# A change to a kernel

A Trainium2 kernel in Tile for eight cores. Each change is traced through the code before it is run; then its result is given, and at the end why.

## The inputs

From the reference program:

~~~python
D_MODEL = 1024
BATCH = 1
SEQ = 1024
DEPTH = 2
N_A_LAYERS = DEPTH // 2
N_B_LAYERS = DEPTH - N_A_LAYERS
CHUNK = 128
A_WIDTH = 2 * D_MODEL
A_GROUPS = 8
A_GROUP_CH = A_WIDTH // A_GROUPS
HEAD_DIM = 64
N_Q_HEADS = D_MODEL // HEAD_DIM
N_KV_HEADS = 4
Q_PER_KV = N_Q_HEADS // N_KV_HEADS
B_WIDTH = N_Q_HEADS * HEAD_DIM
KV_WIDTH = N_KV_HEADS * HEAD_DIM
WINDOW = 128
BLOCK = 128
EPS = 1e-6
kernel_name = "yoco_gmlp_swa_sink_hybrid"
_drawn_inputs = setup_float32
def setup_float32(seed: int = 0) -> dict:
    key = jax.random.key(0)
    ks = jax.random.split(key, 20)
    f32 = jnp.float32
    nrm = lambda k, shape, scale: jax.random.normal(k, shape, f32) * scale
    x = jax.random.normal(ks[0], (BATCH, SEQ, D_MODEL), f32)
    a_w_in = nrm(ks[1], (N_A_LAYERS, D_MODEL, 3 * A_WIDTH), D_MODEL ** -0.5)
    a_ln_g = 1.0 + nrm(ks[2], (N_A_LAYERS, A_WIDTH), 0.05)
    a_ln_b = nrm(ks[3], (N_A_LAYERS, A_WIDTH), 0.02)
    a_w_s = nrm(ks[4], (N_A_LAYERS, A_GROUPS, CHUNK, CHUNK), CHUNK ** -0.5)
    a_b_s = 1.0 + nrm(ks[5], (N_A_LAYERS, A_GROUPS, CHUNK), 0.1)
    a_w_out = nrm(ks[6], (N_A_LAYERS, A_WIDTH, D_MODEL), A_WIDTH ** -0.5)
    a_pre_g = 1.0 + nrm(ks[7], (N_A_LAYERS, D_MODEL), 0.05)
    a_post_g = 1.0 + nrm(ks[8], (N_A_LAYERS, D_MODEL), 0.05)
    kv_norm_g = 1.0 + nrm(ks[9], (D_MODEL,), 0.05)
    w_k = nrm(ks[10], (D_MODEL, KV_WIDTH), D_MODEL ** -0.5)
    w_v = nrm(ks[11], (D_MODEL, KV_WIDTH), D_MODEL ** -0.5)
    b_w_in = nrm(ks[12], (N_B_LAYERS, D_MODEL, 2 * B_WIDTH), D_MODEL ** -0.5)
    b_sinks = nrm(ks[13], (N_B_LAYERS, N_Q_HEADS), 0.5)
    b_w_out = nrm(ks[14], (N_B_LAYERS, B_WIDTH, D_MODEL), B_WIDTH ** -0.5)
    b_pre_g = 1.0 + nrm(ks[15], (N_B_LAYERS, D_MODEL), 0.05)
    b_post_g = 1.0 + nrm(ks[16], (N_B_LAYERS, D_MODEL), 0.05)
    return {"x": x, "a_w_in": a_w_in, "a_ln_g": a_ln_g, "a_ln_b": a_ln_b, "a_w_s": a_w_s,
            "a_b_s": a_b_s, "a_w_out": a_w_out, "a_pre_g": a_pre_g, "a_post_g": a_post_g,
            "kv_norm_g": kv_norm_g, "w_k": w_k, "w_v": w_v, "b_w_in": b_w_in, "b_sinks": b_sinks,
            "b_w_out": b_w_out, "b_pre_g": b_pre_g, "b_post_g": b_post_g}
def setup_float32(seed=0):
    import zlib
    import numpy as np
    out = dict(_drawn_inputs(seed))
    spreads = {}
    factors = {'a_ln_b': 5.672}
    for name, (base, spread) in spreads.items():
        noise = np.random.default_rng([zlib.crc32(name.encode()), seed]).standard_normal(out[name].shape)
        drawn = base * np.exp(spread * noise) if base else spread * noise
        out[name] = __import__('jax').numpy.asarray(drawn.astype(out[name].dtype))
    for name, factor in factors.items():
        out[name] = (out[name] * factor).astype(out[name].dtype)
    return out
def setup_inputs():
    return {k: jnp.asarray(v).astype(jnp.bfloat16) for k, v in setup_float32(0).items()}
~~~

## The kernel

This version passes the check below. Parts that the changes do not touch are left out, as marked.

~~~python
from contextlib import ExitStack
import numpy as np
import ml_dtypes
import concourse.bass as bass
from concourse import mybir
from concourse.libnrt import (
    PhysicalAddress,
    get_dma_mask_from_physical,
    logical_to_physical_core_id,
)
AF = mybir.ActivationFunctionType
ALU = mybir.AluOpType
AX = mybir.AxisListType
BF = mybir.dt.bfloat16
F32 = mybir.dt.float32
I16 = mybir.dt.int16
PE = mybir.EngineType.PE
POOL = mybir.EngineType.Pool
DVE = mybir.EngineType.DVE
ACT = mybir.EngineType.Activation
P = 128
D = 1024
KT = 8
EPS = 1e-6
DEPTH = 4
NH = 16
SLOPES = [2.0 ** (-8.0 * (h + 1) / NH) for h in range(NH)]
BIG = 1.0e30
ARRIVAL = (1, 2, 4, 5, 6, 3, 7)
def input_shard_spec():
    return {}
# ... lines 32 to 34 left out
    ident = (t == c).astype(np.float32)
# ... lines 36 to 48 left out
def kernel(tc, ins, outs):
# ... lines 50 to 58 left out
    half = nc.sync.snap(pid % 2, min_val=0, max_val=1)
# ... lines 60 to 69 left out
    ):
        pb_cm = tc.psum_pool(name="pb", bufs=4)
        pb = pb_cm.__enter__()
        st_peer = sp.tile([P, 4], F32, name="st_peer")
        y_recv = sp.tile([P, D], BF, name="y_recv")
        k_prev = sp.tile([P, 256], BF, name="k_prev")
        v_prev = sp.tile([P, 256], BF, name="v_prev")
        gath = [
            [sp.tile([P, 512], BF, name=f"gath{i}{c}") for c in range(2)] for i in range(1, 8)
# ... lines 79 to 84 left out
        ) as cc:
# ... lines 86 to 127 left out
            def n_eng(a, b):
                return 16 if (a // 4) == (b // 4) else 8
            x_all = x_d[0]
            def rows_of(idx):
                return x_all[bass.ds(idx * P, P), :]
            x_own = sp.tile([P, D], BF, name="x_own")
            x_peer = sp.tile([P, D], BF, name="x_peer")
            base = sp.tile([P, 3 * P], BF, name="base")
            nc.scalar.dma_start(out=base[:], in_=base_d[:, :])
            gr = sp.tile([32, P], BF, name="gr")
            nc.scalar.dma_start(
                out=gr[0:8, :], in_=ins["a_pre_g"][0].rearrange("(k p) -> k p", p=P)
            )
            big = []
            def ld(out, in_):
                inst = nc.sync.dma_start(out=out, in_=in_)
                ins_ = inst.ins
                if len(big) >= DEPTH:
                    tc.add_manual_dep(
# ... lines 147 to 154 left out
            wv = wp.tile([P, KT, D], BF, tag="w0", name="wv")
            wu = wp.tile([P, KT, D], BF, tag="w1", name="wu")
            wz = wp.tile([P, KT, D], BF, tag="w2", name="wz")
            w_in_k = w_in_d[0].rearrange("(k p) n -> p k n", p=P)
            def ld_v(k):
                nc.sync.dma_start(
                    out=wv[:, k, :],
                    in_=w_in_k[:, k, bass.ds(half * D + 2 * D, D)],
                )
            nc.sync.dma_start(out=x_own[:], in_=rows_of(pid))
            ld_v(0)
            nc.sync.dma_start(out=x_peer[:], in_=rows_of(peer))
            for k in range(1, 5):
                ld_v(k)
            nc.sync.dma_start(
                out=gr[16:24, :], in_=ins["kv_norm_g"].rearrange("(k p) -> k p", p=P)
            )
            nc.sync.dma_start(
                out=gr[24:32, :], in_=ins["b_pre_g"][0].rearrange("(k p) -> k p", p=P)
            )
            nc.sync.dma_start(
                out=gr[8:16, :],
                in_=ins["a_ln_g"][0, bass.ds(half * D, D)].rearrange("(k p) -> k p", p=P),
            )
            ws = sp.tile([P, 4, P], BF, name="ws")
            brow = sp.tile([2, D], BF, name="brow")
            trow = sp.tile([2, 512], BF, name="trow")
            nc.gpsimd.memset(brow[:], 1.0)
            rows = sp.tile([P, 4], F32, name="rows")
            nc.sync.dma_start(out=rows[:], in_=rows_d[:, :])
            nc.sync.dma_start(out=brow[0:1, :], in_=ins["a_ln_b"][:, bass.ds(half * D, D)])
            nc.sync.dma_start(
                out=trow[1:2, :],
                in_=ins["a_b_s"][0, bass.ds(half * 4, 4)].rearrange("(o g) t -> o (g t)", o=1),
            )
            nc.sync.dma_start(
                out=ws[:],
                in_=ins["a_w_s"][0, bass.ds(half * 4, 4)].rearrange("g t s -> t g s"),
            )
            for k in range(5, KT):
                ld_v(k)
            def ld_u(f):
                ld(
                    wu[:, :, bass.ts(f, 256)],
                    w_in_k[:, :, bass.ds(half * D + f * 256, 256)],
                )
            def ld_z(f):
                ld(
                    wz[:, :, bass.ts(f, 256)],
                    w_in_k[:, :, bass.ds(half * D + 4 * D + f * 256, 256)],
                )
            for f in range(4):
                ld_u(f)
                ld_z(f)
            wo = wp.tile([P, KT, D], BF, name="wo")
            wo_d = ins["a_w_out"][0]
            for f in range(KT):
                ld(wo[:, f, :], wo_d[bass.ds(half * D + f * P, P), :])
            gpa = sp.tile([P, D], BF, name="gpa")
            gpb = sp.tile([P, D], BF, name="gpb")
            ld(gpa[:], ins["a_post_g"][0].partition_broadcast(P))
            ld(gpb[:], ins["b_post_g"][0].partition_broadcast(P))
            wkv = wp.tile([P, KT, 512], BF, name="wkv")
            wk_k = ins["w_k"].rearrange("(k p) n -> p k n", p=P)
            wv_k = ins["w_v"].rearrange("(k p) n -> p k n", p=P)
            for q in range(2):
                ks = slice(4 * q, 4 * q + 4)
                ld(wkv[:, ks, 0:256], wk_k[:, ks, :])
                ld(wkv[:, ks, 256:512], wv_k[:, ks, :])
            dist = sp.tile([P, P], BF, name="dist")
            sink = sp.tile([P, NH], BF, name="sink")
            nc.sync.dma_start(
                out=dist[:],
                in_=dist_d[bass.ds(notzero, 1)].rearrange("o p n -> (o p) n"),
            )
            nc.sync.dma_start(out=sink[:], in_=ins["b_sinks"][0].partition_broadcast(P))
            wq = wp.tile([P, KT, D], BF, tag="w0", name="wq")
            wzb = wp.tile([P, KT, D], BF, tag="w1", name="wzb")
            b_in_k = ins["b_w_in"][0].rearrange("(k p) n -> p k n", p=P)
            for c in range(2):
                for w, o in ((wq, 0), (wzb, D)):
                    for q in range(4):
                        ks = slice(2 * q, 2 * q + 2)
                        ld(
                            w[:, ks, bass.ts(c, 512)],
                            b_in_k[:, ks, bass.ds(o + c * 512, 512)],
                        )
            wob = wp.tile([P, KT, D], BF, tag="w2", name="wob")
            wob_k = ins["b_w_out"][0].rearrange("(k p) n -> p k n", p=P)
            def ld_wob(after):
                for k in range(KT):
                    first = nc.sync.dma_start(out=wob[:, k, :], in_=wob_k[:, k, :])
                    if k == 0:
                        tc.add_manual_dep(
                            first.ins,
                            after.name,
                            mybir.DependencyInfo(
                                mybir.DependencyClass.Sync, mybir.DependencyReason.DATA
                            ),
                            reason="leave the queues to the exchange",
                        )
            ident = base[:, 0:P]
            triu = base[:, P : 2 * P]
            prevm = base[:, 2 * P : 3 * P]
            neghalf = sp.tile([P, 2], F32, name="neghalf")
            nc.gpsimd.memset(neghalf[:], -0.5)
            ones_f = sp.tile([P, P], F32, name="ones_f")
            nc.gpsimd.memset(ones_f[:], 1.0)
            ones_b = sp.tile([P, 1], BF, name="ones_b")
            nc.gpsimd.memset(ones_b[:], 1.0)
            order = tc.manual_schedule(engines={PE, DVE, ACT, POOL})
            order.__enter__()
            ident_f = sp.tile([P, P], F32, name="ident_f")
            tiny = sp.tile([P, 4], F32, name="tiny")
            warm = sp.tile([P, 512], BF, name="warm")
            nc.vector.memset(warm[:], 0.0)
            nc.vector.memset(tiny[:], 0.0)
            nc.scalar.activation(tiny[:, 0:1], tiny[:, 1:2], AF.Gelu_apprx_tanh)
            def keep_warm(ps, n, cols=512):
                for _ in range(n):
                    nc.tensor.matmul(
                        ps,
                        warm[:, 0:P],
                        warm[:, 0:cols],
                        start=True,
                        stop=True,
                        skip_group_check=True,
                    )
            wm = pb.tile([P, 512], F32, tag="b", name="wm")
            keep_warm(wm[:], 7)
            gains = sp.tile([P, 32], F32, name="gains")
            gps = pb.tile([P, 32], BF, tag="b", name="gps")
            nc.tensor.transpose(gps[:, 0:8], gr[0:8, :], ident[0:8, 0:8])
            nc.vector.tensor_copy(gains[:, 0:8], gps[:, 0:8])
            nc.vector.tensor_copy(ident_f[:], ident)
            ssx = sp.tile([P, 2], F32, name="ssx")
            rstd_x = sp.tile([P, 2], F32, name="rstd_x")
            msx = sp.tile([P, 2], F32, name="msx")
            xTg = sp.tile([P, KT, 2, P], BF, tag="xs", name="xTg")
            v_sb = [sp.tile([P, D], BF, name=f"v_sb{i}") for i in range(2)]
            vps = [
                [pa.tile([P, 512], F32, tag="ac"[i], name=f"vps{i}{c}") for c in range(2)]
                for i in range(2)
            ]
            def x_prep(i, xt):
                sq = rp.tile([P, D], BF, tag="sq", name="sq")
                nc.scalar.activation(sq[:], xt[:], AF.Square, accum_out=ssx[:, i : i + 1])
                for q in range(2):
                    xps = pb.tile([P, 4, P], BF, tag="b", name="xps")
                    for k in range(4):
                        nc.tensor.transpose(xps[:, k, :], xt[:, bass.ts(q * 4 + k, P)], ident)
                    nc.vector.tensor_tensor(
                        xTg[:, q * 4 : q * 4 + 4, i, :],
                        xps[:],
                        gains[:, q * 4 : q * 4 + 4].unsqueeze(2).to_broadcast([P, 4, P]),
                        ALU.mult,
                    )
            def v_mm(k, i, c):
                nc.tensor.matmul(
                    vps[i][c][:],
                    xTg[:, k, i, :],
                    wv[:, k, bass.ts(c, 512)],
                    start=(k == 0),
                    stop=(k == KT - 1),
                )
            def v_k(k, i):
                for c in range(2):
                    v_mm(k, i, c)
            x_prep(0, x_own)
            v_k(0, 0)
            x_prep(1, x_peer)
            nc.vector.tensor_scalar(msx[:], ssx[:], 1.0 / D, EPS, ALU.mult, ALU.add)
            nc.gpsimd.tensor_tensor(rstd_x[:], msx[:], neghalf[:], ALU.pow)
            ssxe = sp.tile([P, 1], F32, name="ssxe")
            nc.vector.tensor_copy(ssxe[:], msx[:, 0:1])
            v_k(1, 0)
            v_k(0, 1)
            v_k(1, 1)
            v_k(2, 0)
            v_k(2, 1)
            v_k(3, 0)
            v_k(3, 1)
            rbc = pb.tile([P, 2, P], F32, tag="b", name="rbc")
            for i in range(2):
                dg = rp.tile([P, P], F32, tag="dg", name="dg")
                nc.vector.tensor_scalar_mul(dg[:], ident_f[:], rstd_x[:, i : i + 1])
                nc.tensor.matmul(rbc[:, i, :], ones_f[:], dg[:], start=True, stop=True)
            hT = sp.tile([P, KT, 2, P], BF, tag="hh", name="hT")
            for q in range(4):
                nc.vector.tensor_tensor(
                    hT[:, q * 2 : q * 2 + 2, :, :].rearrange("p k i t -> p k (i t)"),
                    xTg[:, q * 2 : q * 2 + 2, :, :].rearrange("p k i t -> p k (i t)"),
                    rbc[:].rearrange("p i t -> p (i t)").unsqueeze(1).to_broadcast([P, 2, 256]),
                    ALU.mult,
                )
            v_k(4, 0)
            v_k(4, 1)
            gps2 = pb.tile([P, 32], BF, tag="b", name="gps2")
            nc.tensor.transpose(gps2[:, 0:32], gr[0:32, :], ident[0:32, 0:32])
            nc.vector.tensor_copy(gains[:, 8:32], gps2[:, 8:32])
            ghalf = sp.tile([P, 8], F32, name="ghalf")
            nc.vector.tensor_scalar_mul(ghalf[:], gains[:, 8:16], 0.5)
            v_k(5, 0)
            v_k(5, 1)
            wcT = sp.tile([P, 4, P], BF, name="wcT")
            wps = pb.tile([P, 4, P], BF, tag="b", name="wps")
            for g in range(4):
                nc.tensor.transpose(wps[:, g, :], ws[:, g, :], ident)
            nc.vector.tensor_tensor(
                wcT[:], wps[:], triu.unsqueeze(1).to_broadcast([P, 4, P]), ALU.mult
            )
            stats = sp.tile([P, 2, 2, 6], F32, name="stats")
            st_own = sp.tile([P, 4], F32, name="st_own")
            st_send = sp.tile([P, 4], F32, name="st_send")
# ... lines 369 to 372 left out
            for i in range(2):
                for c in range(2):
                    nc.scalar.activation(
                        v_sb[i][:, bass.ts(c, 512)],
                        vps[i][c][:],
                        AF.Gelu_apprx_tanh,
                        scale=rstd_x[:, i : i + 1],
                    )
                    nc.vector.bn_stats(stats[:, i, c, :], v_sb[i][:, bass.ts(c, 512)])
                sti = stats[:, i, :, :].rearrange("p c s -> p (c s)")
                nc.vector.bn_aggr(st_send[:, 2 * (1 - i) : 2 * (1 - i) + 2], sti)
# ... lines 384 to 392 left out
            def uz_mm(w, f2, name):
                ps = pb.tile([P, 2, 256], F32, tag="b", name=name)
                for j in range(2):
                    f = 2 * f2 + j
                    for k in range(KT):
                        nc.tensor.matmul(
                            ps[:, j, :],
                            w[:, k, bass.ts(f, P)],
                            hT[:, k, :, :].rearrange("p i t -> p (i t)"),
                            start=(k == 0),
# ... lines 403 to 405 left out
            def u_part(f2):
                ups = uz_mm(wu, f2, "ups")
                u_sb = rp.tile([P, 2, 256], BF, tag="u_sb", bufs=4, name="u_sb")
                nc.scalar.activation(u_sb[:], ups[:], AF.Gelu_apprx_tanh)
                uzs[f2] = [u_sb]
            def z_part(f2):
                zps = uz_mm(wz, f2, "zps")
                t_sb = rp.tile([P, 2, 256], BF, tag="t_sb", name="t_sb")
                nc.scalar.activation(t_sb[:], zps[:], AF.Tanh, scale=0.5)
                a_sb = rp.tile([P, 2, 256], BF, tag="a_sb", bufs=4, name="a_sb")
                nc.vector.scalar_tensor_tensor(
                    a_sb[:], t_sb[:], 1.0, zps[:], ALU.add, ALU.mult
                )
                uzs[f2].append(a_sb)
            rps = pb.tile([1, 512], F32, tag="b", name="rps")
            nc.tensor.matmul(
                rps[:], ones_b[:], wcT[:].rearrange("p g t -> p (g t)"), start=True, stop=True
            )
            nc.scalar.copy(trow[0:1, :], rps[:])
            u_part(0)
            corr = sp.tile([P, KT, P], F32, tag="cf", name="corr")
            for q in range(2):
                cps = pb.tile([P, 4, P], F32, tag="b", name="cps")
                for j in range(4):
                    f = q * 4 + j
                    nc.tensor.matmul(
                        cps[:, j, :],
                        brow[:, bass.ts(f, P)],
                        trow[:, bass.ts(f // 2, P)],
                        start=True,
                        stop=True,
                    )
                nc.scalar.mul(corr[:, q * 4 : q * 4 + 4, :], cps[:], 0.5)
            z_part(0)
            st_m = sp.tile([P, 2], F32, name="st_m")
            st_d = sp.tile([P, 2], F32, name="st_d")
            st_v = sp.tile([P, 2], F32, name="st_v")
            ln_r = sp.tile([P, 2], F32, name="ln_r")
            ln_b = sp.tile([P, 2], F32, name="ln_b")
            nc.vector.tensor_tensor(st_d[:], st_own[:, 0:4:2], st_peer[:, 0:4:2], ALU.subtract)
            nc.vector.tensor_tensor(st_v[:], st_own[:, 1:4:2], st_peer[:, 1:4:2], ALU.add)
            nc.vector.tensor_tensor(st_d[:], st_d[:], st_d[:], ALU.mult)
            nc.vector.tensor_tensor(st_m[:], st_own[:, 0:4:2], st_peer[:, 0:4:2], ALU.add)
            nc.vector.scalar_tensor_tensor(
                st_v[:], st_d[:], 0.5, st_v[:], ALU.mult, ALU.add
            )
            nc.vector.tensor_scalar(st_v[:], st_v[:], 0.5, EPS, ALU.mult, ALU.add)
            nc.gpsimd.tensor_tensor(ln_r[:], st_v[:], neghalf[:], ALU.pow)
            u_part(1)
            nc.vector.scalar_tensor_tensor(
                ln_b[:], st_m[:], -0.5, ln_r[:], ALU.mult, ALU.mult
            )
            vh = v_sb
            for i in range(2):
                nc.vector.tensor_scalar(
# ... lines 461 to 463 left out
                    ln_b[:, i : i + 1],
                    ALU.mult,
                    ALU.add,
                )
            s_sb = sp.tile([P, KT, 2, P], BF, tag="xs", name="s_sb")
            def spatial(q):
                sps = pa.tile([P, 2, 2, P], F32, tag="a", name="sps")
                for j in range(2):
                    f = 2 * q + j
                    for i in range(2):
                        nc.tensor.matmul(
                            sps[:, j, i, :],
                            vh[i][:, bass.ts(f, P)],
                            wcT[:, q, :],
                            start=True,
                            stop=True,
                        )
                for j in range(2):
                    f = 2 * q + j
                    nc.vector.scalar_tensor_tensor(
                        s_sb[:, f, :, :],
                        sps[:, j, :, :],
                        ghalf[:, f : f + 1],
                        corr[:, f, :].unsqueeze(1).to_broadcast([P, 2, P]),
                        ALU.mult,
                        ALU.add,
                    )
            y_t = [sp.tile([P, KT, P], BF, name=f"y_t{i}") for i in range(2)]
            def us_part(f2):
                us = rp.tile([P, 2, 256], BF, tag="us", name="us")
                nc.vector.tensor_tensor(
                    us[:],
                    uzs[f2][0][:],
                    s_sb[:, 2 * f2 : 2 * f2 + 2, :, :].rearrange("p j i t -> p j (i t)"),
                    ALU.mult,
                )
                uzs[f2].append(us)
            def y_part(f2, i):
                u_sb, a_sb, us = uzs[f2]
                nc.vector.tensor_tensor(
                    y_t[i][:, 2 * f2 : 2 * f2 + 2, :],
                    us[:, :, bass.ts(i, P)],
                    a_sb[:, :, bass.ts(i, P)],
                    ALU.mult,
                )
            def yprod(f2):
                us_part(f2)
                y_part(f2, 1)
# ... lines 512 to 530 left out
            distw = sp.tile([P, KT, P], BF, name="distw")
# ... lines 532 to 534 left out
            gpa32 = sp.tile([P, D], BF, name="gpa32")
            nc.vector.tensor_scalar_mul(gpa32[:], gpa[:], 32.0)
            gpb32 = sp.tile([P, D], BF, name="gpb32")
            nc.vector.tensor_scalar_mul(gpb32[:], gpb[:], 32.0)
            nsink = sp.tile([P, NH], F32, name="nsink")
            nc.vector.tensor_scalar_mul(nsink[:], sink[:], -1.0)
            lg = sp.tile([P, NH, P + 2], F32, name="lg")
            nc.vector.tensor_copy(lg[:, :, P], nsink[:])
            ppy = [pa.tile([P, 512], F32, tag="c", name=f"ppy{c}") for c in range(2)]
            cols = [(0, 512), (512, 256), (768, 256)]
            ssy = sp.tile([P, 4], F32, name="ssy")
            yg = sp.tile([P, D], BF, name="yg")
            y_out = sp.tile([P, D], BF, name="y_out")
            hps = [pb.tile([P, 4, P], F32, tag="b", name=f"hps{q}") for q in range(2)]
            def y_mm(ps, i, c0, n, fs, last):
                for f in fs:
                    nc.tensor.matmul(
                        ps[:, 0:n],
                        y_t[i][:, f, :],
                        wo[:, f, bass.ds(c0, n)],
                        start=(f == 0),
                        stop=(f == last),
                    )
# ... lines 558 to 560 left out
            y_mm(ppy[1], 1, 512, 512, range(6, 8), 7)
            nc.scalar.copy(y_out[:, 0:512], ppy[0][:])
            nc.vector.tensor_copy(y_out[:, 512:1024], ppy[1][:])
            send(1, lambda r: [(r ^ 1, y_recv[:], y_out[:])], lambda r: [(1, 16, y_recv[:])])
            yps = [
                pa.tile([P, 512], F32, tag="a", name="yps0"),
                pa.tile([P, 512], F32, tag="a", name="yps1"),
                pa.tile([P, 512], F32, tag="c", name="yps2"),
            ]
            yap = [yps[i][:, 0:n] for i, (c0, n) in enumerate(cols)]
            def ss_part(ps, acc):
                n = ps.shape[1]
                sqy = rp.tile([P, 512], BF, tag="sq", name="sqy")
                nc.scalar.activation(sqy[:, 0:n], ps, AF.Square, accum_out=acc)
            def rms_pow(a, name):
                r = sp.tile([P, 1], F32, name=name)
                nc.gpsimd.tensor_tensor(r[:], a, neghalf[:, 0:1], ALU.pow)
                return r
            def g_part(dst, ps, g, c0):
                n = ps.shape[1]
                nc.vector.tensor_tensor(
                    dst[:, bass.ds(c0, n)], ps, g[:, bass.ds(c0, n)], ALU.mult
                )
            sums = sp.tile([P, 2, 3], F32, name="sums")
            def yy_part(i):
                c0, n = cols[i]
                junk = rp.tile([P, 512], BF, tag="sq", name="junk")
                nc.scalar.activation(
                    junk[:, 0:n],
                    yg[:, bass.ds(c0, n)],
                    AF.Square,
                    scale=1.0 / 32.0,
                    accum_out=sums[:, 0, i : i + 1],
                )
            def xy_mul(i):
                c0, n = cols[i]
                xyp = rp.tile([P, 512], BF, tag="sqx", bufs=3, name="xyp")
                nc.vector.tensor_tensor(
                    xyp[:, 0:n], x_own[:, bass.ds(c0, n)], yg[:, bass.ds(c0, n)], ALU.mult
                )
                return xyp
            def xy_sum(i, xyp):
                c0, n = cols[i]
                junk = rp.tile([P, 512], BF, tag="sq", name="junk")
                nc.scalar.activation(
                    junk[:, 0:n],
                    xyp[:, 0:n],
                    AF.Copy,
                    scale=2.0 / D,
                    accum_out=sums[:, 1, i : i + 1],
                )
            def xy_reduce(i):
                c0, n = cols[i]
                xyp = rp.tile([P, 512], BF, tag="sqx", bufs=3, name="xyp")
                nc.vector.tensor_tensor_reduce(
                    xyp[:, 0:n],
                    x_own[:, bass.ds(c0, n)],
                    yg[:, bass.ds(c0, n)],
                    2.0 / D,
                    0.0,
                    ALU.mult,
                    ALU.add,
                    sums[:, 1, i : i + 1],
                )
            def y_add(i):
                c0, n = cols[i]
                nc.tensor.matmul(
                    yap[i], ident, y_recv[:, bass.ds(c0, n)], start=False, stop=True
                )
            y_mm(yps[0], 0, 0, 512, range(KT), -1)
            for k in range(KT):
                nc.tensor.matmul(
                    hps[k // 4][:, k % 4, :],
                    x_own[:, bass.ts(k, P)],
                    ident,
                    start=(k % 4 == 0),
                    stop=False,
                    skip_group_check=True,
                )
            y_mm(yps[1], 0, 512, 256, range(KT), -1)
            y_add(0)
            y_add(1)
            ss_part(yap[0], ssy[:, 0:1])
            g_part(yg, yap[0], gpa32, 0)
            ss_part(yap[1], ssy[:, 1:2])
            g_part(yg, yap[1], gpa32, 512)
            nc.vector.tensor_scalar(
                ssy[:, 3:4], ssy[:, 0:1], ssy[:, 1:2], D * EPS, ALU.add, ALU.add
            )
            y_mm(yps[2], 0, 768, 256, range(KT), -1)
            y_add(2)
            ss_part(yap[2], ssy[:, 2:3])
            yy_part(0)
            yy_part(1)
            sya = sp.tile([P, 1], F32, name="sya")
            nc.vector.tensor_tensor(sya[:], ssy[:, 2:3], ssy[:, 3:4], ALU.add)
            ry = rms_pow(sya[:], "ry")
            g_part(yg, yap[2], gpa32, 768)
            xyp0 = xy_mul(0)
            xy_sum(0, xyp0)
            dgy = sp.tile([P, P], BF, name="dgy")
            nc.vector.tensor_scalar_mul(dgy[:], ident, ry[:, 0:1])
            yy_part(2)
            xy_reduce(1)
            xy_reduce(2)
            keep = pb.tile([P, 512], F32, tag="b", name="keep")
            keep_warm(keep[:], 6)
            for q in range(2):
                for j in range(4):
                    k = q * 4 + j
                    nc.tensor.matmul(
                        hps[q][:, j, :],
                        yg[:, bass.ts(k, P)],
                        dgy[:],
                        start=False,
                        stop=True,
                        skip_group_check=True,
                    )
            keep_warm(keep[:], 2)
            hkq = sp.tile([P, 2, KT, P], BF, tag="hh", name="hkq")
            hTk = hkq[:, 0]
            hTq = hkq[:, 1]
            def hk_part(q):
                nc.vector.tensor_tensor(
                    hTk[:, q * 4 : q * 4 + 4, :],
                    hps[q][:],
                    gains[:, 16 + q * 4 : 20 + q * 4].unsqueeze(2).to_broadcast([P, 4, P]),
                    ALU.mult,
                )
            def hq_part(q):
                for j in range(4):
                    k = q * 4 + j
                    nc.scalar.activation(
                        hTq[:, k, :], hps[q][:, j, :], AF.Copy, scale=gains[:, 24 + k : 25 + k]
                    )
            hk_part(0)
            hq_part(0)
            ssh = sp.tile([P, 4], F32, name="ssh")
            nc.vector.tensor_reduce(ssh[:, 0:2], sums[:], AX.X, ALU.add)
            hk_part(1)
            hq_part(1)
            nc.vector.scalar_tensor_tensor(
                ssh[:, 2:3], ssh[:, 0:1], ry[:, 0:1], ssh[:, 1:2], ALU.mult, ALU.add
            )
            nc.vector.scalar_tensor_tensor(
                ssh[:, 3:4], ssh[:, 2:3], ry[:, 0:1], ssxe[:], ALU.mult, ALU.add
            )
            rh32 = rms_pow(ssh[:, 3:4], "rh32")
            kps2 = pa.tile([P, 256], F32, tag="a", name="kps2")
            vps2 = pa.tile([P, 256], F32, tag="a", name="vps2")
            for c, ps in enumerate((kps2, vps2)):
                for k in range(KT):
                    nc.tensor.matmul(
                        ps[:],
                        hTk[:, k, :],
                        wkv[:, k, bass.ts(c, 256)],
                        start=(k == 0),
                        stop=(k == KT - 1),
                    )
            k_own = sp.tile([P, 256], BF, name="k_own")
            v_own = sp.tile([P, 256], BF, name="v_own")
            nc.vector.tensor_scalar_mul(k_own[:], kps2[:], rh32[:, 0:1])
            send(2, lambda r: [((r + 1) % 8, k_prev[:], k_own[:])], lambda r: [])
            rh16 = sp.tile([P, 1], F32, name="rh16")
            nc.vector.tensor_scalar_mul(rh16[:], rh32[:], 0.5)
            rhi = sp.tile([P, 1], F32, name="rhi")
            nc.vector.reciprocal(rhi[:], rh32[:])
            v_copy = nc.vector.tensor_scalar_mul(v_own[:], vps2[:], rh32[:, 0:1])
            ld_wob(v_copy.ins)
            send(
                3,
# ... lines 732 to 737 left out
            srh = sp.tile([P, 2], F32, name="srh")
            nc.vector.tensor_scalar_mul(srh[:], rows[:, 0:2], rh32[:, 0:1])
            dist_r = sp.tile([P, KT, P], F32, tag="xs", name="dist_r")
            nc.scalar.activation(dist_r[:, 0:2, :], distw[:, 0:2, :], AF.Copy, scale=rhi[:, 0:1])
            h1 = sp.tile([P, D], F32, tag="cf", name="h1")
            def h1_part(c):
                nc.vector.scalar_tensor_tensor(
                    h1[:, bass.ts(c, 512)],
                    yg[:, bass.ts(c, 512)],
                    ry[:, 0:1],
                    x_own[:, bass.ts(c, 512)],
                    ALU.mult,
                    ALU.add,
                )
            qT = sp.tile([P, KT, P], BF, name="qT")
            def q_mm(b, qps, js):
                for j in js:
                    p = b * 4 + j
                    for k in range(KT):
                        nc.tensor.matmul(
                            qps[:, j, :],
                            wq[:, k, bass.ts(p, P)],
                            hTq[:, k, :],
                            start=(k == 0),
                            stop=(k == KT - 1),
                        )
            def q_out(b, qps, j0, n):
                nc.scalar.activation(
                    qT[:, b * 4 + j0 : b * 4 + j0 + n, :],
                    qps[:, j0 : j0 + n, :],
                    AF.Copy,
                    scale=rows[:, 2:3],
                )
            kT = sp.tile([P, 4, 2, P], BF, name="kT")
            vd = sp.tile([P, 256], BF, name="vd")
            def kt_part(src, u):
                kps = pa.tile([P, 4, P], BF, tag="a", name="kps")
                for j in range(4):
                    for u2 in range(2):
                        nc.tensor.transpose(
                            kps[u2 * 64 : u2 * 64 + 64, j, :], src[:, bass.ts(j, 64)], ident
                        )
                nc.vector.tensor_copy(kT[:, :, u, :], kps[:])
            sz = sp.tile([P, NH, 64], BF, name="sz")
            def z_mm(c, zp, ks):
                for k in ks:
                    nc.tensor.matmul(
                        zp[:],
                        hTq[:, k, :],
                        wzb[:, k, bass.ts(c, 512)],
                        start=(k == 0),
                        stop=(k == KT - 1),
                    )
            tzs = {}
            def z_tanh(c, zp):
                tzs[c] = rp.tile([P, 512], BF, tag="tz", name="tz")
                nc.scalar.activation(tzs[c][:], zp[:], AF.Tanh, scale=rh16[:, 0:1])
            def z_out(c, zp, a=0, b=8):
                nc.vector.scalar_tensor_tensor(
                    sz[:, c * 8 + a : c * 8 + b, :].rearrange("p h d -> p (h d)"),
                    tzs[c][:, 64 * a : 64 * b],
                    1.0,
                    zp[:, 64 * a : 64 * b],
                    ALU.add,
                    ALU.mult,
                )
            negm = sp.tile([P, NH], F32, name="negm")
            den = sp.tile([P, NH], F32, name="den")
            rr = sp.tile([P, NH], F32, name="rr")
            pm_mask = prevm.bitcast(I16).unsqueeze(1).to_broadcast([P, 2, P])
            y2 = sp.tile([P, D], BF, name="y2")
            y2T = sp.tile([P, KT, P], BF, name="y2T")
            pexp = sp.tile([P, NH, P + 2], BF, name="pexp")
            szr = sp.tile([P, NH, 64], BF, name="szr")
# ... lines 812 to 814 left out
            def att_qk(j):
                att = [
                    pt.tile([P, 2, 2, P], F32, tag="t", name=f"att{par}") for par in range(2)
# ... lines 818 to 830 left out
            def att_cp(att):
                for a in att:
                    nc.vector.copy_predicated(a[:, :, 0, :], pm_mask, a[:, :, 1, :])
# ... lines 834 to 846 left out
            def att_exp(h):
                nc.scalar.activation(
                    pexp[:, h, 0 : P + 1],
                    lg[:, h, 0 : P + 1],
                    AF.Exp,
                    bias=negm[:, h : h + 1],
                    scale=-1.0,
                    accum_out=den[:, h : h + 1],
                )
            def att_mins(j, att):
                for n in range(4):
                    att_min(j, att, n)
            def att_exps(h0, n=4):
                for h in range(h0, h0 + n):
                    att_exp(h)
            def att_rr(h0, n=4):
                hb = slice(h0, h0 + n)
                nc.vector.reciprocal(rr[:, hb], den[:, hb])
            def att_sz(h0, n=4):
                hb = slice(h0, h0 + n)
                nc.gpsimd.tensor_tensor(
                    szr[:, hb, :],
                    sz[:, hb, :],
                    rr[:, hb].unsqueeze(2).to_broadcast([P, n, 64]),
                    ALU.mult,
                )
            def att_pt(h0, n=4, ptp=None):
                if ptp is None:
                    ptp = pa.tile([P, 4, P], BF, tag="c", name="ptp")
                for i in range(n):
                    nc.tensor.transpose(ptp[:, i, :], pexp[:, h0 + i, 0:P], ident)
                pTs[h0] = ptp
            def att_pte(h0, copy, n=4):
                pT = rp.tile([P, 4, P], BF, tag="pT", bufs=4, name="pT")
                copy(pT[:, 0:n, :], pTs[h0][:, 0:n, :])
                pTs[h0] = pT
            def att_mask(h0, eng, n=4):
                pTo = rp.tile([P, 4, P], BF, tag="pTo", bufs=4, name="pTo")
                eng.tensor_tensor(
                    pTo[:, 0:n, :],
                    pTs[h0][:, 0:n, :],
                    triu.unsqueeze(1).to_broadcast([P, n, P]),
                    ALU.mult,
                )
                pTs[h0] = (pTs[h0], pTo)
            def att_o(h0, n=4, ot=None):
                pT, pTo = pTs[h0]
                j = h0 // 4
                if ot is None:
                    ot = pa.tile([P, 512], F32, tag="c", name="ot")
# ... lines 897 to 916 left out
            def att_y(h0, n=4):
                nc.vector.scalar_tensor_tensor(
                    y2[:, 64 * h0 : 64 * (h0 + n)],
                    pTs[h0][:, 0 : 64 * n],
                    rh16[:, 0:1],
                    szr[:, h0 : h0 + n, :].rearrange("p h d -> p (h d)"),
                    ALU.mult,
                    ALU.mult,
                )
            def att_yT(h0, n=4):
                k0, m = h0 // 2, n // 2
                tps = pTs[h0][:, 256:384].bitcast(BF).rearrange("p (i t) -> p i t", i=2)
                for i in range(m):
                    nc.tensor.transpose(tps[:, i, :], y2[:, bass.ts(k0 + i, P)], ident)
                pTs[h0] = tps
            def att_yTe(h0, n=4, copy=nc.scalar.copy):
                k0, m = h0 // 2, n // 2
                copy(y2T[:, k0 : k0 + m, :], pTs[h0][:, 0:m, :])
            zout = []
            def out_mm(h0, n=4, cs=(0, 1)):
                if not zout:
                    zout.append(pa.tile([P, 512], F32, tag="a", name="zout0")[:])
                    zout.append(pt.tile([P, 512], F32, tag="t", name="zout1")[:])
# ... lines 940 to 948 left out
            qps0 = pa.tile([P, 4, P], F32, tag="c", name="qps")
# ... lines 950 to 963 left out
            qps1 = pa.tile([P, 4, P], F32, tag="c", name="qps")
# ... lines 965 to 973 left out
            zp0 = pa.tile([P, 512], F32, tag="a", name="zp")
# ... lines 975 to 991 left out
            zp1 = pa.tile([P, 512], F32, tag="a", name="zp")
# ... lines 993 to 1012 left out
            zout.append(pa.tile([P, 512], F32, tag="a", name="zout0")[:])
            zout.append(pt.tile([P, 512], F32, tag="t", name="zout1")[:])
            att_o(4, 4, pt.tile([P, 512], F32, tag="t", name="ot"))
# ... lines 1016 to 1023 left out
            pt12 = pt.tile([P, 4, P], BF, tag="t", name="ptp")
# ... lines 1025 to 1032 left out
            pt14 = pt.tile([P, 4, P], BF, tag="t", name="ptp")
# ... lines 1034 to 1042 left out
            att_o(14, 2, pa.tile([P, 512], F32, tag="a", name="ot"))
# ... lines 1044 to 1052 left out
            sso = sp.tile([P, 2], F32, name="sso")
            og = sp.tile([P, D], BF, name="og")
# ... lines 1055 to 1057 left out
            soa = sp.tile([P, 1], F32, name="soa")
# ... lines 1059 to 1063 left out
            fin = [sp.tile([P, 512], BF, name=f"fin{c}") for c in range(2)]
# ... lines 1065 to 1094 left out
~~~

## The check

Each version is built for the chip and then run in the instruction-level simulator with its race detector on. The run must end, and the outputs must be finite and agree with the reference within bounds. A version can fail by a data race, a semaphore race, a deadlock, NaN or inf, wrong values, a read of memory that it has not written, or a refusal by the build. The simulator fills memory that was never written with NaN and refuses most reads of bytes that still belong to an earlier tile. Tile gives a tile its slot at its first write; tiles of one tag take their slots in the order in which the code first writes them, while other ready work may be reordered; a deadlock over slots is found when the kernel is built.

## Change 1, to the kernel above

~~~diff
--- before.py
+++ after.py
@@ -134,7 +134,7 @@
             x_peer = sp.tile([P, D], BF, name="x_peer")
             base = sp.tile([P, 3 * P], BF, name="base")
             nc.scalar.dma_start(out=base[:], in_=base_d[:, :])
-            gr = sp.tile([32, P], BF, name="gr")
+            gr = sp.tile([40, P], BF, name="gr")
             nc.scalar.dma_start(
                 out=gr[0:8, :], in_=ins["a_pre_g"][0].rearrange("(k p) -> k p", p=P)
             )
@@ -177,15 +177,12 @@
                 in_=ins["a_ln_g"][0, bass.ds(half * D, D)].rearrange("(k p) -> k p", p=P),
             )
             ws = sp.tile([P, 4, P], BF, name="ws")
-            brow = sp.tile([2, D], BF, name="brow")
-            trow = sp.tile([2, 512], BF, name="trow")
-            nc.gpsimd.memset(brow[:], 1.0)
+            bs = sp.tile([P, 4, P], BF, name="bs")
             rows = sp.tile([P, 4], F32, name="rows")
             nc.sync.dma_start(out=rows[:], in_=rows_d[:, :])
-            nc.sync.dma_start(out=brow[0:1, :], in_=ins["a_ln_b"][:, bass.ds(half * D, D)])
             nc.sync.dma_start(
-                out=trow[1:2, :],
-                in_=ins["a_b_s"][0, bass.ds(half * 4, 4)].rearrange("(o g) t -> o (g t)", o=1),
+                out=gr[32:40, :],
+                in_=ins["a_ln_b"][0, bass.ds(half * D, D)].rearrange("(k p) -> k p", p=P),
             )
             nc.sync.dma_start(
                 out=ws[:],
@@ -206,6 +203,13 @@
             for f in range(4):
                 ld_u(f)
                 ld_z(f)
+                if f == 0:
+                    nc.sync.dma_start(
+                        out=bs[:].rearrange("p g t -> p (g t)"),
+                        in_=ins["a_b_s"][0, bass.ds(half * 4, 4)]
+                        .rearrange("g t -> (g t)")
+                        .partition_broadcast(P),
+                    )
             wo = wp.tile([P, KT, D], BF, name="wo")
             wo_d = ins["a_w_out"][0]
             for f in range(KT):
@@ -258,13 +262,10 @@
             prevm = base[:, 2 * P : 3 * P]
             neghalf = sp.tile([P, 2], F32, name="neghalf")
             nc.gpsimd.memset(neghalf[:], -0.5)
-            ones_f = sp.tile([P, P], F32, name="ones_f")
-            nc.gpsimd.memset(ones_f[:], 1.0)
-            ones_b = sp.tile([P, 1], BF, name="ones_b")
+            ones_b = sp.tile([P, P], BF, name="ones_b")
             nc.gpsimd.memset(ones_b[:], 1.0)
             order = tc.manual_schedule(engines={PE, DVE, ACT, POOL})
             order.__enter__()
-            ident_f = sp.tile([P, P], F32, name="ident_f")
             tiny = sp.tile([P, 4], F32, name="tiny")
             warm = sp.tile([P, 512], BF, name="warm")
             nc.vector.memset(warm[:], 0.0)
@@ -282,11 +283,10 @@
                     )
             wm = pb.tile([P, 512], F32, tag="b", name="wm")
             keep_warm(wm[:], 7)
-            gains = sp.tile([P, 32], F32, name="gains")
+            gains = sp.tile([P, 40], F32, name="gains")
             gps = pb.tile([P, 32], BF, tag="b", name="gps")
             nc.tensor.transpose(gps[:, 0:8], gr[0:8, :], ident[0:8, 0:8])
             nc.vector.tensor_copy(gains[:, 0:8], gps[:, 0:8])
-            nc.vector.tensor_copy(ident_f[:], ident)
             ssx = sp.tile([P, 2], F32, name="ssx")
             rstd_x = sp.tile([P, 2], F32, name="rstd_x")
             msx = sp.tile([P, 2], F32, name="msx")
@@ -335,10 +335,25 @@
             v_k(3, 0)
             v_k(3, 1)
             rbc = pb.tile([P, 2, P], F32, tag="b", name="rbc")
-            for i in range(2):
-                dg = rp.tile([P, P], F32, tag="dg", name="dg")
-                nc.vector.tensor_scalar_mul(dg[:], ident_f[:], rstd_x[:, i : i + 1])
-                nc.tensor.matmul(rbc[:, i, :], ones_f[:], dg[:], start=True, stop=True)
+            r_hi = sp.tile([P, 2], BF, name="r_hi")
+            nc.vector.tensor_copy(r_hi[:], rstd_x[:])
+            r_hf = sp.tile([P, 4], F32, name="r_hf")
+            nc.vector.tensor_copy(r_hf[:, 0:2], r_hi[:])
+            nc.vector.tensor_tensor(r_hf[:, 2:4], rstd_x[:], r_hf[:, 0:2], ALU.subtract)
+            dgx = sp.tile([P, 2, 2, P], BF, name="dgx")
+            for u in range(2):
+                for i in range(2):
+                    nc.vector.tensor_scalar_mul(
+                        dgx[:, u, i, :], ident, r_hf[:, 2 * u + i : 2 * u + i + 1]
+                    )
+            for u in range(2):
+                nc.tensor.matmul(
+                    rbc[:].rearrange("p i t -> p (i t)"),
+                    ones_b[:],
+                    dgx[:, u].rearrange("p i t -> p (i t)"),
+                    start=(u == 0),
+                    stop=(u == 1),
+                )
             hT = sp.tile([P, KT, 2, P], BF, tag="hh", name="hT")
             for q in range(4):
                 nc.vector.tensor_tensor(
@@ -349,9 +364,11 @@
                 )
             v_k(4, 0)
             v_k(4, 1)
-            gps2 = pb.tile([P, 32], BF, tag="b", name="gps2")
-            nc.tensor.transpose(gps2[:, 0:32], gr[0:32, :], ident[0:32, 0:32])
-            nc.vector.tensor_copy(gains[:, 8:32], gps2[:, 8:32])
+            gps2 = pb.tile([P, 40], BF, tag="b", name="gps2")
+            nc.tensor.transpose(gps2[:, 0:40], gr[0:40, :], ident[0:40, 0:40])
+            nc.vector.tensor_copy(gains[:, 8:40], gps2[:, 8:40])
+            bhalf = sp.tile([P, 8], F32, name="bhalf")
+            nc.vector.tensor_scalar_mul(bhalf[:], gains[:, 32:40], 0.5)
             ghalf = sp.tile([P, 8], F32, name="ghalf")
             nc.vector.tensor_scalar_mul(ghalf[:], gains[:, 8:16], 0.5)
             v_k(5, 0)
@@ -417,25 +434,27 @@
                     a_sb[:], t_sb[:], 1.0, zps[:], ALU.add, ALU.mult
                 )
                 uzs[f2].append(a_sb)
-            rps = pb.tile([1, 512], F32, tag="b", name="rps")
+            rps = pb.tile([P, 4, P], F32, tag="b", name="rps")
             nc.tensor.matmul(
-                rps[:], ones_b[:], wcT[:].rearrange("p g t -> p (g t)"), start=True, stop=True
-            )
-            nc.scalar.copy(trow[0:1, :], rps[:])
+                rps[:].rearrange("p g t -> p (g t)"),
+                ones_b[:],
+                wcT[:].rearrange("p g t -> p (g t)"),
+                start=True,
+                stop=True,
+            )
+            bsh = sp.tile([P, 4, P], F32, name="bsh")
+            nc.gpsimd.tensor_scalar_mul(bsh[:], bs[:], 0.5)
             u_part(0)
             corr = sp.tile([P, KT, P], F32, tag="cf", name="corr")
-            for q in range(2):
-                cps = pb.tile([P, 4, P], F32, tag="b", name="cps")
-                for j in range(4):
-                    f = q * 4 + j
-                    nc.tensor.matmul(
-                        cps[:, j, :],
-                        brow[:, bass.ts(f, P)],
-                        trow[:, bass.ts(f // 2, P)],
-                        start=True,
-                        stop=True,
-                    )
-                nc.scalar.mul(corr[:, q * 4 : q * 4 + 4, :], cps[:], 0.5)
+            for f in range(KT):
+                nc.vector.scalar_tensor_tensor(
+                    corr[:, f, :],
+                    rps[:, f // 2, :],
+                    bhalf[:, f : f + 1],
+                    bsh[:, f // 2, :],
+                    ALU.mult,
+                    ALU.add,
+                )
             z_part(0)
             st_m = sp.tile([P, 2], F32, name="st_m")
             st_d = sp.tile([P, 2], F32, name="st_d")
@@ -628,15 +647,6 @@
                     yap[i], ident, y_recv[:, bass.ds(c0, n)], start=False, stop=True
                 )
             y_mm(yps[0], 0, 0, 512, range(KT), -1)
-            for k in range(KT):
-                nc.tensor.matmul(
-                    hps[k // 4][:, k % 4, :],
-                    x_own[:, bass.ts(k, P)],
-                    ident,
-                    start=(k % 4 == 0),
-                    stop=False,
-                    skip_group_check=True,
-                )
             y_mm(yps[1], 0, 512, 256, range(KT), -1)
             y_add(0)
             y_add(1)
@@ -652,19 +662,29 @@
             ss_part(yap[2], ssy[:, 2:3])
             yy_part(0)
             yy_part(1)
+            ry = sp.tile([P, 1], F32, name="ry")
             sya = sp.tile([P, 1], F32, name="sya")
-            nc.vector.tensor_tensor(sya[:], ssy[:, 2:3], ssy[:, 3:4], ALU.add)
-            ry = rms_pow(sya[:], "ry")
+            nc.gpsimd.tensor_tensor(sya[:], ssy[:, 2:3], ssy[:, 3:4], ALU.add)
+            nc.gpsimd.tensor_tensor(ry[:], sya[:], neghalf[:, 0:1], ALU.pow)
+            xy_reduce(1)
             g_part(yg, yap[2], gpa32, 768)
             xyp0 = xy_mul(0)
-            xy_sum(0, xyp0)
             dgy = sp.tile([P, P], BF, name="dgy")
             nc.vector.tensor_scalar_mul(dgy[:], ident, ry[:, 0:1])
             yy_part(2)
-            xy_reduce(1)
+            xy_sum(0, xyp0)
             xy_reduce(2)
+            for k in range(KT):
+                nc.tensor.matmul(
+                    hps[k // 4][:, k % 4, :],
+                    x_own[:, bass.ts(k, P)],
+                    ident,
+                    start=(k % 4 == 0),
+                    stop=False,
+                    skip_group_check=True,
+                )
             keep = pb.tile([P, 512], F32, tag="b", name="keep")
-            keep_warm(keep[:], 6)
+            keep_warm(keep[:], 4)
             for q in range(2):
                 for j in range(4):
                     k = q * 4 + j
@@ -694,16 +714,24 @@
                         hTq[:, k, :], hps[q][:, j, :], AF.Copy, scale=gains[:, 24 + k : 25 + k]
                     )
             hk_part(0)
-            hq_part(0)
+            for k in range(4, 8):
+                nc.scalar.activation(
+                    hTk[:, k, :], hps[1][:, k - 4, :], AF.Copy, scale=gains[:, 16 + k : 17 + k]
+                )
+            hq_part(1)
             ssh = sp.tile([P, 4], F32, name="ssh")
             nc.vector.tensor_reduce(ssh[:, 0:2], sums[:], AX.X, ALU.add)
-            hk_part(1)
-            hq_part(1)
             nc.vector.scalar_tensor_tensor(
                 ssh[:, 2:3], ssh[:, 0:1], ry[:, 0:1], ssh[:, 1:2], ALU.mult, ALU.add
             )
             nc.vector.scalar_tensor_tensor(
                 ssh[:, 3:4], ssh[:, 2:3], ry[:, 0:1], ssxe[:], ALU.mult, ALU.add
+            )
+            nc.vector.tensor_tensor(
+                hTq[:, 0:4, :],
+                hps[0][:],
+                gains[:, 24:28].unsqueeze(2).to_broadcast([P, 4, P]),
+                ALU.mult,
             )
             rh32 = rms_pow(ssh[:, 3:4], "rh32")
             kps2 = pa.tile([P, 256], F32, tag="a", name="kps2")
~~~

### Trace

**Step 1. Inventory, in the diff's order.**
- `gr` grows from 32 to 40 partitions.
- `brow`, `trow`, their memset and their two loads go. `bs` [P,4,P] BF appears, and `gr[32:40]` receives `a_ln_b`.
- A broadcast load of `a_b_s` into `bs` is placed after `ld_z(0)`.
- `ones_f` and `ident_f` go. `ones_b` becomes [P,P].
- `gains` becomes [P,40], and the `ident_f` copy goes.
- `rbc` is now made from a two-term bf16 split: `r_hi`, `r_hf`, `dgx`, and two accumulating matmuls.
- `gps2` becomes [P,40], and `bhalf` is new.
- `rps` becomes [P,4,P] in tag "b". `bsh` is made on Pool, `corr` on DVE, and the `cps` tiles go.
- The eight `x_own` matmuls into `hps` move below the sums. `keep_warm` drops from 6 to 4.
- `sya` and `ry` are made on Pool. `xy_reduce(1)` moves up and `xy_sum(0)` moves down.
- `hTk`/`hTq` are split anew: DVE reads `hps[0]`, ACT reads `hps[1]`.

**Step 2. `gr` and `gains`.** Are all 40 rows written before `gr[0:40, :]` is transposed? Rows 0:8 come from the scalar DMA, 8:16 from `a_ln_g`, 16:24 from `kv_norm_g`, 24:32 from `b_pre_g`, and 32:40 from `out=gr[32:40, :]`. The source, `a_ln_b[0, ds(half*D, D)]`, has 1024 elements, or 8 rows of 128. All these loads are traced before the transpose, so each is a dependency of it. The contraction has 40 partitions starting at 0, both operands have 40 rows, and `ident[0:40, 0:40]` lies inside `base`. The output is 40 two-byte columns, an even count starting at 0, so the pairwise transpose write described on the Trainium skill's PSUM page puts each element at its own address. `gains[:, 8:40]` is then filled, and columns 0:8 were filled earlier. Every index is covered.

**Step 3. The `rbc` rebuild.** Does it yield the same broadcast? `r_hi` is bf16 of `rstd_x`, `r_hf[:, 0:2]` is that value in fp32, and `r_hf[:, 2:4]` is the remainder. The scalar index `2*u + i` gives 0, 1 for u=0 and 2, 3 for u=1: high terms, then low terms. `dgx[:, 0]` holds diagonals of exact bf16 values. `dgx[:, 1]` holds remainders rounded to bf16, a relative error near 2^-17 of the whole. With `ones_b` [128,128] stationary, out[m, n] is the sum over k of the diagonals, which is r for column n in every row m. The output is 256 fp32 columns, 1 KiB, in one bank. u=0 has `start=True` and clears the bank's bits; u=1 accumulates over the same columns. No other matmul into that tile intervenes. All operands are bf16 and the sum is fp32. `hT` reads `rbc` afterwards with unchanged shape, so the values hold.

**Step 4. Do removed names have readers left?** In the printed text `ones_f` and `ident_f` are read only in the replaced `dg` loop, and `brow`/`trow` only in the removed matmuls and copy. The left-out lines cannot be inspected for them.

**Step 5. `bs`.** The source slice [4,128] is flattened to 512 contiguous elements and broadcast to 128 partitions; the destination is `p (g t)`, also 512. Could the load sit behind something that waits for its consumer? The loads traced before it fill first-generation tiles `wv`, `wu`, `wz`. The slot reuses by `wq` and `wzb` are traced later. Its consumer chain is Pool `bsh`, then DVE `corr`, and nothing earlier needs `corr`. There is no cycle.

**Step 6. `corr` arithmetic.** The old value was 0.5·(b[fP+p]·colsum[g,t] + b_s[g,t]). The new one is `rps[:, f//2, :]` times `bhalf[:, f]` plus `bsh[:, f//2, :]`. At f=0 the group is 0 and the gain column 32; at f=3, group 1 and column 35; at f=7, group 3 and column 39. `bhalf` is half of `gains[:, 32:40]`, and `bsh` is half of `bs`. All 128 rows of `rps` hold the column sums because `ones_b` has 128 columns. The result is equal, with less bf16 rounding than before.

**Step 7. Operand legality there.** The DVE instruction takes one PSUM tensor (`rps`), one SBUF tensor (`bsh`) and an SBUF scalar, all starting at partition 0. This respects the Trainium skill's limit of one PSUM tensor input for VectorE. Pool's new `tensor_scalar_mul` reads and writes SBUF only. `rps` is 2 KiB, exactly one bank.

**Step 8. Tag "b" around `rps`.** `pb` has 4 slots. After `rps` come `ups`, `zps`, then the next `ups`. The PE order is `rps`, `ups`, `zps`; the DVE order is eight `corr` instructions, then `a_sb`. `corr` waits on `rps`, `bsh` and `bhalf`, and `bhalf` is earlier on DVE. Even if `rps` is held for long, its release needs only DMA and Pool work. Pool's `bsh` precedes `ln_r`, which waits on later DVE work. The left-out exchange does not consume `bsh` in any printed line. No wait closes a loop.

**Step 9. Space.** Additions per partition are about 1024 (`bs`) + 2048 (`bsh`) + 1024 (`dgx`) + 254 (`ones_b`) plus small tiles. Removals are 2048 + 1024 + 512 + 512 plus the "dg" slots. Growth is negligible or negative.

**Step 10. Pool `sya`/`ry`.** `ssy[:, 2:3]` comes from ACT and `ssy[:, 3:4]` from DVE, both traced before. The two Pool instructions use the same partitions, so each core reads only what it wrote, and `sya` is a tracked tile anyway. `neghalf[:, 0:1]` is the exponent. `ry` is written before `dgy` reads it.

**Step 11. Reordered sums.** `xy_reduce(1)` reads `yg` columns 512:768, written by `g_part(yg, yap[1], gpa32, 512)` earlier. Tag "sqx" with 3 bufs serves `xy_reduce(1)`, `xy_mul(0)` and `xy_reduce(2)`: three tiles, three slots. The ACT order is `yy_part(0)`, `yy_part(1)`, `yy_part(2)`, `xy_sum(0)`; the DVE order is `xy_reduce(1)`, `g_part`, `xy_mul(0)`, `dgy`, `xy_reduce(2)`. `yy_part(2)` waits on `g_part`, and `xy_sum(0)` on `xy_mul(0)`. `dgy` waits on Pool, which waits on ACT's `ss_part(yap[2])`, ahead of both. All six `sums` columns are written before `tensor_reduce`.

**Step 12. `hps` moved.** The first writes are still `hps0`, `hps1`, then `keep` in tag "b". At k=0 `start=True` clears the bank; k=1..3 find clear bits and overwrite disjoint columns; k=4 repeats this in bank 1. `keep_warm` starts groups only in its own bank. The `yg` matmuls use `start=False` with the bits set, so they add. `x_own` is still not overwritten.

**Step 13. The `hTk`/`hTq` split.** `hk_part(0)` gives hTk 0:4. The ACT loop k=4..7 reads `hps[1][:, k-4]` with gain 16+k = 20..23, equal to the old `20:24`. `hq_part(1)` gives hTq 4:8 with gains 28..31. DVE writes hTq 0:4 from `hps[0]` with gains 24..27. Do ACT and DVE meet in a bank? `hps[0]` is read only by DVE and `hps[1]` only by ACT, so there is less sharing than before. All 16 slices are written before the k, q and z matmuls read them. The DVE multiply stands before `rh32`'s consumers and waits on nothing after it.

**Step 14. Weighing.** No fault was found in the printed lines. The riskiest new access is DVE's `corr` read of `rps` with `bhalf` and `bsh`. It is closed by `nc.vector.tensor_scalar_mul(bhalf[:], gains[:, 32:40], 0.5)` and the full 128-row `rps` matmul. Residual doubt lies in unseen readers of the removed names. The forecast is that the version passes.

Verdict before the run: it passes the check (chance of passing: 90 in 100).

### Result

The version passed the check.

## Why change 1 passed

A near version was refused by the build:

~~~text
AssertionError: tensor_scalar on nc.gpsimd: op0=add and op1=pow must each be one of bypass, add, subtract, mult, max, min, is_equal, is_gt, is_ge, is_le, is_lt, the Pool engine's TENSOR_SCALAR op set (neuron-cc: NCC_IXCG966 "Instruction engine check failed (Pool)"; a bit-vector op pair is a Vector-engine-only form there, NCC_IBIR766). not_equal and the bit-vector ops run on nc.vector.tensor_scalar; divide, pow, mod and abs_max on neither engine's tensor_scalar
~~~

From that version to this one:

~~~diff
--- before.py
+++ after.py
@@ -664,7 +664,7 @@
             yy_part(1)
             ry = sp.tile([P, 1], F32, name="ry")
-            nc.gpsimd.tensor_scalar(
-                ry[:], ssy[:, 2:3], ssy[:, 3:4], -0.5, ALU.add, ALU.pow
-            )
+            sya = sp.tile([P, 1], F32, name="sya")
+            nc.gpsimd.tensor_tensor(sya[:], ssy[:, 2:3], ssy[:, 3:4], ALU.add)
+            nc.gpsimd.tensor_tensor(ry[:], sya[:], neghalf[:, 0:1], ALU.pow)
             xy_reduce(1)
             g_part(yg, yap[2], gpa32, 768)
~~~

The pass holds most narrowly at `ry`, now made wholly on Pool. The sum and the power are two instructions:

`nc.gpsimd.tensor_tensor(sya[:], ssy[:, 2:3], ssy[:, 3:4], ALU.add)`
`nc.gpsimd.tensor_tensor(ry[:], sya[:], neghalf[:, 0:1], ALU.pow)`

The near version fused them into one `nc.gpsimd.tensor_scalar` with `ALU.add, ALU.pow`. The build refused that: its message says both ops must be in Pool's TENSOR_SCALAR set, and that `pow` is on neither engine's `tensor_scalar`. The rule comes from the message. That Pool's `tensor_tensor` takes `pow` comes from the code: `rms_pow` and the `rstd_x` line already use it in the passing kernel, with `neghalf` as the exponent tile.

The split is safe as data flow. `sya` is a tracked tile of one column, written and read on the same partitions. `ssy[:, 2:3]` is written by `ss_part(yap[2], ssy[:, 2:3])` and `ssy[:, 3:4]` by the earlier DVE sum. All operands are SBUF tiles, so Pool's lack of a PSUM port does not matter.

The remaining edits keep their values up to rounding: `gains[:, 32:40]` is filled before `bhalf`, `rps` has 128 equal rows before `corr`, and the `x_own` matmuls into `hps` still precede the `yg` ones that add to them.

The trace in hindsight. The forecast was right. One clause of step 8 is too narrow: the release of `rps` needs the eight `corr` instructions on DVE, and `bhalf` behind a TensorE transpose, besides DMA and Pool work. Its conclusion stands, since those DVE instructions come before `a_sb` and wait on nothing later. Step 10 decided the place that the near version broke: it traced the writers of `ssy`, the order of `sya` and `ry`, and the exponent operand. It did not ask whether `pow` is an allowed op in that instruction form, which is the very point of the near version's refusal. Step 14 put the riskiest access at `corr` instead; steps 6 and 7 close that one. Steps 4 and 8 leaned on left-out lines: the doubt about unseen readers of `ones_f`, `ident_f`, `brow` and `trow`, and about the exchange, is settled by the pass. Behaviour on a chip is not run.

To carry over. When a sum and a power are moved to Pool or fused there, check each op against the set allowed for that instruction form: `pow` was accepted in Pool's `tensor_tensor` here and refused in `tensor_scalar`.
